# A change to a kernel

A Trainium2 kernel in raw Bass for eight cores. Each change is traced through the code before it is run; then its result is given, and at the end why.

## The inputs

From the reference program:

~~~python
D_MODEL = 2048
BATCH = 16
SEQ = 256
DEPTH = 1
DEC_BATCH = 4
DEC_SEQ = 2048
PAST_LEN = 256
GRID_W = 64
ATT_HEAD_DIM = 64
V_HEAD_DIM = 2 * ATT_HEAD_DIM
ATT_WIDTH = D_MODEL // 2
N_ATT_HEADS = ATT_WIDTH // V_HEAD_DIM
QK_WIDTH = N_ATT_HEADS * 2 * ATT_HEAD_DIM
SGU_WIDTH = D_MODEL // 2
SGU_GROUP_DIM = 128
N_SGU_GROUPS = SGU_WIDTH // SGU_GROUP_DIM
CHUNK = 128
MIX_WIDTH = ATT_WIDTH + SGU_WIDTH
IN_WIDTH = 2 * QK_WIDTH + ATT_WIDTH + 2 * SGU_WIDTH
D_FF = 4 * D_MODEL
Q_BLOCK = 128
ROPE_BASE = 10000.0
EPS = 1e-6
kernel_name = "hybrid_diffattn_sgu_dit_step"
def setup_inputs(seed: int = 0) -> dict:
    key = jax.random.key(seed)
    ks = jax.random.split(key, 24)
    f32 = jnp.float32
    nrm = lambda k, s, sc: jax.random.normal(k, s, f32) * sc
    L, D = DEPTH, D_MODEL
    return {
        "x_prompt": nrm(ks[0], (BATCH, SEQ, D), 1.0),
        "x_sample": nrm(ks[1], (DEC_BATCH, DEC_SEQ, D), 1.0),
        "cache_k": nrm(ks[2], (DEC_BATCH, L, PAST_LEN, N_ATT_HEADS, 2, ATT_HEAD_DIM), 1.0),
        "cache_v": nrm(ks[3], (DEC_BATCH, L, PAST_LEN, N_ATT_HEADS, V_HEAD_DIM), 1.0),
        "c": nrm(ks[4], (DEC_BATCH, D), 1.0),
        "c_ctx": nrm(ks[5], (D,), 1.0),
        "w_ada": nrm(ks[6], (L, D, 6 * D), 0.5 * D ** -0.5),
        "b_ada": nrm(ks[7], (L, 6 * D), 0.02),
        "norm1_w": 1.0 + nrm(ks[8], (L, D), 0.02),
        "norm2_w": 1.0 + nrm(ks[9], (L, D), 0.02),
        "w_in": nrm(ks[10], (L, D, IN_WIDTH), D ** -0.5),
        "q_norm_w": 1.0 + nrm(ks[11], (L, ATT_HEAD_DIM), 0.02),
        "k_norm_w": 1.0 + nrm(ks[12], (L, ATT_HEAD_DIM), 0.02),
        "lambda_q1": nrm(ks[13], (L, ATT_HEAD_DIM), 0.1),
        "lambda_k1": nrm(ks[14], (L, ATT_HEAD_DIM), 0.1),
        "lambda_q2": nrm(ks[15], (L, ATT_HEAD_DIM), 0.1),
        "lambda_k2": nrm(ks[16], (L, ATT_HEAD_DIM), 0.1),
        "subln_w": 1.0 + nrm(ks[17], (L, V_HEAD_DIM), 0.02),
        "sgu_norm_w": 1.0 + nrm(ks[18], (L, SGU_WIDTH), 0.02),
        "w_s": nrm(ks[19], (L, N_SGU_GROUPS, CHUNK, CHUNK), CHUNK ** -0.5),
        "b_s": 1.0 + nrm(ks[20], (L, N_SGU_GROUPS, CHUNK), 0.01),
        "w_o": nrm(ks[21], (L, MIX_WIDTH, D), MIX_WIDTH ** -0.5),
        "w_ff1": nrm(ks[22], (L, D, D_FF), D ** -0.5),
        "w_ff2": nrm(ks[23], (L, D_FF, D), D_FF ** -0.5),
    }
~~~

## The kernel

This version passes the check below. Parts that the changes do not touch are left out, as marked.

~~~python
import heapq
import math
from collections import deque
import numpy as np
import concourse.bass as bass
import concourse.mybir as mybir
from concourse.bass_utils import run_bass_kernel_spmd
F32 = mybir.dt.float32
BF16 = mybir.dt.bfloat16
AF = mybir.ActivationFunctionType
ALU = mybir.AluOpType
AX = mybir.AxisListType
D = 2048
# ... lines 14 to 17 left out
K = 1024
SB = 16512
# ... lines 20 to 30 left out
LAT = {"pe": 330.0, "act": 200.0, "dve": 150.0, "pool": 200.0}
class Node:
    __slots__ = ("eng", "dma", "sem", "val", "snap")
class Ev:
    __slots__ = ("done", "cbs")
    def __init__(self):
        self.done = False
        self.cbs = []
    def then(self, f):
        if self.done:
            f()
        else:
            self.cbs.append(f)
    def fire(self):
        self.done = True
        cbs, self.cbs = self.cbs, []
        for f in cbs:
            f()
class Pool:
    def __init__(self, S, items=()):
        self.S = S
# ... lines 52 to 54 left out
    def give(self, x):
        for r in self.want:
            if r[0] == "fix" and x in r[2]:
                r[2].discard(x)
                if not r[2]:
                    self.want.remove(r)
                    self.S.wake(r[3], None)
                return
        self.free.append(x)
        self.serve()
# ... lines 65 to 90 left out
class Sched:
    def __init__(self, nc):
        self.nc = nc
        self.eng = {"pe": nc.tensor, "act": nc.scalar, "dve": nc.vector, "pool": nc.gpsimd, "sp": nc.sync}
# ... lines 95 to 103 left out
        self.bank = [dict() for _ in range(8)]
# ... lines 105 to 110 left out
        self.seq = 0
# ... lines 112 to 121 left out
    def sbuf(self, name, shape, dt, off):
        h = self.nc.alloc_sbuf_tensor_at(name, list(shape), dt, offset=off)
        a = h[:]
        size = 2 if dt == BF16 else 4
        row = int(np.prod(shape[1:]))
        assert off % 32 == 0 and off + row * size <= SBEND, (name, off)
        self.tens[a.tensor.name] = ("s", off, row, size)
        return a
# ... lines 130 to 140 left out
        key = (ap.tensor.name, ap.offset, ap.ap)
# ... lines 142 to 162 left out
    def add(self, eng, fn, reads=(), writes=(), key=None, dr=(), dw=()):
        dma = key is not None
        deps = set()
        sr, sw, banks = [], [], set()
# ... lines 167 to 209 left out
        if dma and key in self.dlast:
# ... lines 211 to 231 left out
        wl = list(waits.items())
# ... lines 233 to 241 left out
        nd.eng = eng
# ... lines 243 to 279 left out
    def post(self, eng, cost, emit, lat, mode=None, nbytes=0, prio=None):
        ev = Ev()
        self.seq += 1
        heapq.heappush(self.q[eng], (self.prio if prio is None else prio, self.seq, ev, cost, emit, lat, mode, nbytes))
        self.backlog[eng] += cost
        self.at(0, lambda: self.dispatch(eng))
        return ev
# ... lines 287 to 289 left out
        _, _, ev, cost, emit, lat, mode, nbytes = heapq.heappop(self.q[eng])
# ... lines 291 to 335 left out
    def spawn(self, gen, prio):
        th = Thread()
        th.gen, th.prio, th.end = gen, prio, Ev()
        self.live += 1
        self.wake(th, None)
        return th.end
# ... lines 342 to 371 left out
            def one():
                n[0] -= 1
                if n[0] == 0:
                    self.wake(th, None)
# ... lines 376 to 384 left out
    def pick(self, costs):
        return min(costs, key=lambda e: max(self.until[e], self.now) + self.backlog[e] + costs[e])
    def is_ps(self, ap):
        return self.tens[ap.tensor.name][0] == "p"
    def mm(self, ops, mode="full", cost=None, prio=None):
        def fn(e):
            for o, l, r, st, sp in ops:
                ins = e.matmul(o, lhsT=l, rhs=r, start=st, stop=sp, skip_group_check=True)
            return ins
        if cost is None:
            cost = sum(count(o[2]) / 2.4 + 2.5 for o in ops) * 1.01
        return self.post("pe", cost, lambda: self.add("pe", fn, reads=[x for o in ops for x in (o[1], o[2])],
                                                      writes=[o[0] for o in ops]), LAT["pe"], mode=mode, prio=prio)
    def tr(self, ops, ident):
        def fn(e):
            for o, i in ops:
                ins = e.transpose(o, i, ident)
            return ins
        return self.post("pe", 57.0 * len(ops), lambda: self.add("pe", fn, reads=[o[1] for o in ops] + [ident],
                                                                 writes=[o[0] for o in ops]), LAT["pe"], mode="full")
    def cact(self, n, aps=0, accum=False):
        return (170 if n > 64 else 205) + 0.833 * n + 93 * aps + (190 if accum else 0)
    def cdve(self, aps, n, two=False, scal=0, accum=False):
# ... lines 408 to 416 left out
    def act(self, out, in_, func, bias=0.0, scale=1.0, accum=None):
        rd = [in_] + [x for x in (bias, scale) if not isinstance(x, float)]
        kw = {} if accum is None else {"accum_out": accum}
        return self.post("act", self.cact(count(in_), len(rd) - 1, accum is not None), lambda: self.add(
            "act", lambda e: e.activation(out=out, in_=in_, func=func, bias=bias, scale=scale, **kw),
            reads=rd, writes=[out] + ([accum] if accum is not None else [])), LAT["act"])
    def acts(self, ops, cost, table=()):
# ... lines 424 to 434 left out
    def tt(self, out, a, b, op, eng="dve"):
        if eng == "any":
            eng = self.pick({"dve": self.cdve((out, a, b), count(a), two=True), "pool": 150 + 2.5 * count(a)})
        cost = self.cdve((out, a, b), count(a), two=True) if eng == "dve" else 150 + 2.5 * count(a)
        return self.post(eng, cost, lambda: self.add(eng, lambda e: e.tensor_tensor(out=out, in0=a, in1=b, op=op),
                                                     reads=[a, b], writes=[out]), LAT[eng])
    def ts(self, out, a, s1, s2, op0, op1=ALU.bypass):
        rd = [a] + [x for x in (s1, s2) if x is not None and not isinstance(x, float)]
        kw = {} if s2 is None else {"op1": op1}
        return self.post("dve", self.cdve((out, a), count(a), scal=len(rd) - 1), lambda: self.add(
            "dve", lambda e: e.tensor_scalar(out=out, in0=a, scalar1=s1, scalar2=s2, op0=op0, **kw), reads=rd, writes=[out]), LAT["dve"])
    def affine(self, out, a, scale, bias):
        n = count(a)
        e = self.pick({"act": self.cact(n, 2 if bias is not None and scale is not None else 1), "dve": self.cdve((out, a), n, scal=2)})
        if scale is None:
            if e == "act":
                return self.act(out, a, AF.Identity, bias=bias)
            return self.ts(out, a, bias, None, ALU.add)
        if e == "act":
            if bias is None:
                return self.act(out, a, AF.Copy, scale=scale)
            return self.act(out, a, AF.Identity, bias=bias, scale=scale)
# ... lines 457 to 462 stand in the diff
        return self.post("dve", (140 + count(a)) / 0.96 + (85 if accum is not None else 0), lambda: self.add(
            "dve", lambda e: e.scalar_tensor_tensor(out=out, in0=a, scalar=s, in1=b, op0=op0, op1=op1, **kw),
            reads=rd, writes=[out] + ([accum] if accum is not None else [])), LAT["dve"])
    def copy(self, out, a, eng="any"):
        if eng == "any":
            eng = self.pick({"act": self.cact(count(a)), "dve": self.cdve((out, a), count(a))})
        if eng == "act":
            return self.act(out, a, AF.Copy)
        return self.post("dve", self.cdve((out, a), count(a)), lambda: self.add(
            "dve", lambda e: e.tensor_copy(out=out, in_=a), reads=[a], writes=[out]), LAT["dve"])
# ... lines 473 to 479 left out
    def load(self, out, src, key, cast=False, dr=(), prio=None, parts=1):
        if parts > 1:
# ... lines 482 to 484 left out
            def one():
                left[0] -= 1
                if not left[0]:
                    ev.fire()
# ... lines 489 to 491 left out
        eng = "pool" if cast else "sp"
# ... lines 493 to 495 left out
    def store(self, dst, in_, key, dw=(), prio=None, rows=128):
        nb = rows * count(in_) * (2 if in_.dtype == BF16 else 4)
        return self.post("sp", 450.0, lambda: self.add(
            "sp", lambda e: e.dma_start(out=dst, in_=in_), reads=[in_], key=key, dw=dw), 0, nbytes=nb, prio=prio)
    def turn(self, out, in_, key, sbuf_src=True, dr=(), prio=None):
        n = count(out)
        return self.post("sp", 300.0 + 1.7 * n, lambda: self.add(
            "sp", lambda e: e.dma_start_transpose(out=out, in_=in_), reads=[in_] if sbuf_src else [], writes=[out], key=key, dr=dr),
            0, nbytes=n * 256 * 2, prio=prio)
# ... lines 505 to 509 left out
def count(ap):
    return int(np.prod([n for _, n in ap.ap[1:]]))
def bview(ap, dims):
    return bass.AP(ap.tensor, ap.offset, [list(ap.ap[0])] + [list(d) for d in dims])
def flat(ap):
    n = len(ap.shape)
    if n == 2:
        return ap
    names = "abcd"[:n - 1]
    return ap.rearrange("p %s -> p (%s)" % (" ".join(names), " ".join(names)))
def build_program():
    nc = bass.Bass("TRN2", target_bir_lowering=False)
    def din(name, shape):
        return nc.dram_tensor(name, list(shape), F32, kind="ExternalInput").ap()
    def dout(name, shape):
        return nc.dram_tensor(name, list(shape), F32, kind="ExternalOutput").ap()
# ... lines 526 to 528 left out
    wa0 = din("wa0", [8, 128, 8192]); wa1 = din("wa1", [32, 128, 4096])
    bcol = din("bcol", [128, 4, 16, 2]); brow = din("brow", [16, 16, 32])
    nwc = din("nwc", [128, 2, 16, 2])
    wqkv = din("wqkv", [12, 128, 4096])
    wg = din("wg", [4, 128, 4096]); wu = din("wu", [8, 128, 2048]); wo = din("wo", [4, 128, 8192])
    wf1 = din("wf1", [32, 128, 4096]); wf2 = din("wf2", [32, 128, 4096])
    qkw = din("qkw", [128, 4, 64]); lamv = din("lamv", [128, 4, 64])
    sublnw = din("sublnw", [128, 128]); sgunw = din("sgunw", [128, 8])
# ... lines 537 to 544 left out
    def xrows(tt):
        return xp[tt * 128:(tt + 1) * 128, :] if tt < 4 else xs[(tt - 4) * 128:(tt - 3) * 128, :]
    def yrows(tt):
        return yp[tt * 128:(tt + 1) * 128, :] if tt < 4 else ys[(tt - 4) * 128:(tt - 3) * 128, :]
    S = Sched(nc)
    PS = S.psum("ps")
    PSB = PS.bitcast(BF16)
    banks = Pool(S, range(8))
    def bank(j):
        return PS[:, j * 512:(j + 1) * 512]
    def bank16(j):
        return PSB[:, j * 1024:(j + 1) * 1024]
# ... lines 557 to 562 left out
    identb = const("identb", [128, 128], BF16)
    scT = const("scT", [128, 16, 32], BF16)
    A1 = const("A1", [128, 16, 2]); S1 = const("S1", [128, 16, 2])
    A2 = const("A2", [128, 16, 2]); S2 = const("S2", [128, 16, 2])
    nw_t = const("nw_t", [128, 2, 16, 2]); bcol_t = const("bcol_t", [128, 4, 16, 2])
    sel_t = const("sel_t", [128, 2]); subw = const("subw", [128, 128]); sgw = const("sgw", [128, 8])
    qkw_t = const("qkw_t", [128, 4, 64])
    neglam = const("neglam", [128, 1]); epsc = const("epsc", [128, 1])
    gp = const("gp", [16, 4, 32])
    gsts = Pool(S, [const("gst%d" % i, [16, 32]) for i in range(2)])
    brs = [const("br%d" % i, [16, 32]) for i in range(2)]
    stats = Pool(S, [const("st%d" % i, [128, 8]) for i in range(24)])
    modc = const("modc", [128, 4, 2])
    assert o[0] <= 6 * K, o[0]
    cosq = S.sbuf("cosq", [128, 8, 64], BF16, SB + 6 * K); sinq = S.sbuf("sinq", [128, 8, 64], BF16, SB + 7 * K)
# ... lines 578 to 588 stand in the diff
    KT, QT, VV = [], [], []
    for i in range(2):
        b = b0 + i * SLOT
        KT.append(S.sbuf("KT%d" % i, [128, 22, 2, 128], BF16, b))
        QT.append(S.sbuf("QT%d" % i, [128, 12, 2, 128], BF16, b + 11264))
        VV.append(S.sbuf("VV%d" % i, [128, 22, 2, 130], BF16, b + 11264 + 6144))
    slot1 = b0 + SLOT
    z1 = b0 + 2 * SLOT
    p1 = z1 + 16 * K
    sqs = Pool(S, [S.sbuf("sq%d" % i, [128, 512], F32, z1 + i * 2048) for i in range(2)])
# ... lines 599 to 604 stand in the diff
    Ps = Pool(S)
    modl = S.sbuf("modl", [128, 256], F32, p1 + 12 * K)
# ... lines 607 to 623 stand in the diff
    def link(op, ev):
        op.then(ev.fire)
# ... lines 626 to 660 stand in the diff
        a = S.memset(scT, 0.0)
        yield S.act(cE_t, cT_t, AF.Exp, scale=-1.0)
        yield S.act(cE_t, cE_t, AF.Ln, bias=1.0)
# ... lines 664 to 686 stand in the diff
        yield ops + [ld]
        yield [S.tt(dst.rearrange("p t (h d) -> p t h d", h=2), bview(tab[:, 0, 0:1], ((32, n), (0, 2), (1, 32))),
                    bview(qkw_t[:, w, 0:1], ((0, n), (32, 2), (1, 32))), ALU.mult) for dst, n, w in ((cosk, 16, 2), (cosq, 8, 0))]
        yield S.load(tab, rsin, "tab", cast=False)
        for dst, n, w in ((sink, 16, 3), (sinq, 8, 1)):
            for hf in range(2):
                done.append(S.stt(dst[:, :, hf * 32:hf * 32 + 32], tab[:, 0:n, :], 2.0 * hf - 1.0,
                                  qkw_t[:, w:w + 1, hf * 32:hf * 32 + 32].to_broadcast([128, n, 32]), ALU.mult, ALU.mult))
        done.append(S.ts(subw, subw, 1.0 - LAM_INIT, None, ALU.mult))
        yield [S.tt(lam_p[:, j, :], lam_t[:, 2 * j, :], lam_t[:, 2 * j + 1, :], ALU.mult) for j in range(2)]
        st = yield stats
        yield S.red(st[:, 0:2], lam_p)
        yield S.act(st[:, 2:4], st[:, 0:2], AF.Exp)
        yield S.tt(neglam, st[:, 3:4], st[:, 2:3], ALU.subtract)
        yield S.ts(neglam, neglam, -LAM_INIT, None, ALU.add)
# ... lines 702 to 709 stand in the diff
        yield S.mm([(b[:, i * 2:i * 2 + 2], mod[:, i * 128:(i + 1) * 128], sel_t, i == 0, i == m - 1) for i in range(m)],
                   mode="f32", cost=110.0 * m)
        src = b[:, 0:2 * m].rearrange("p (k r) -> p k r", r=2)
        bc = bcol_t[:, 2 * which + ch, k0:k0 + m, :]
        A, B = (A1, S1) if which == 0 else (A2, S2)
        if ch == 0:
            yield S.tt(B[:, k0:k0 + m, :], src, bc, ALU.add)
        else:
            yield S.tt(modc[:, 0:m, :], src, bc, ALU.add)
            yield S.stt(A[:, k0:k0 + m, :], modc[:, 0:m, :], 1.0, nw_t[:, which, k0:k0 + m, :], ALU.add, ALU.mult)
    def ada0():
        yield [sc_ev, const_ev]
        for u in range(8):
# ... lines 723 to 731 stand in the diff
            if u % 2 == 1:
                mod_ev[u // 2].fire()
# ... lines 734 to 745 stand in the diff
    def early_tile(tt):
        yield [xnev[tt], ident_ev]
        src = xn[xnbuf[tt]]
        last = []
        for q in range(2):
            j = yield banks
            yield S.tr([(bank16(j)[:, i * 128:(i + 1) * 128], src[:, (q * 8 + i) * 128:(q * 8 + i + 1) * 128]) for i in range(8)], identb)
            c = S.copy(hT[:, q * 8:q * 8 + 8, tt * 128:(tt + 1) * 128], bank16(j).rearrange("p (k t) -> p k t", k=8))
            c.then(lambda j=j: banks.give(j))
            last.append(c)
# ... lines 756 to 790 stand in the diff
    QTev = [evs(6) for _ in range(4)]
    VVev = [evs(11) for _ in range(4)]
    proj_end, att_end, sc_end, av_done = evs(4), evs(5), evs(5), evs(5)
    outs = [t2s] + [t3s] * 3
    chains = {p: [] for p in range(4)}
    for e in (att_end, sc_end, av_done):
        e[4].fire()
    def chain_qk(b, kind, t0, p, op):
# ... lines 799 to 815 stand in the diff
        yield S.red(st, g8(sq))
# ... lines 817 to 831 stand in the diff
                    ops.append(S.tt(bview(kf[:, hf * 16:hf * 16 + 1], ((64, 8), (32, 2), (1, 16))),
# ... lines 833 to 856 stand in the diff
        ct, sn = (cosq, sinq) if kind == "q" else (cosk, sink)
        ops = [S.tt(bview(t1, ((256, 2), (64, 4), (1, 64))), bview(zn, ((256, 2), (64, 4), (1, 64))),
                    bview(ct[:, ti, :], ((64, 2), (0, 4), (1, 64))), ALU.mult, eng="any" if PO else "dve")]
        d3 = ((256, 2), (64, 4), (1, 32))
        for hf in range(2):
# ... lines 862 to 872 stand in the diff
        s = p % 2
        yield [op, att_end[p - 2 if p >= 2 else 4]]
        dst = VV[s][:, t0:t0 + 2, :, 0:128]
        v4 = lambda a: a.rearrange("p (t h d) -> p t h d", t=2, h=2)
        sv_rows = sv[t0 * 128:(t0 + 2) * 128, p * 256:(p + 1) * 256].rearrange("(t p) n -> p t n", p=128) if t0 < 4 else None
        if t0 < 4:
            vf = yield outs[p]
            yield S.copy(vf, bank(b))
            banks.give(b)
            yield S.copy(dst, v4(vf))
        else:
            yield S.copy(dst, v4(bank(b)))
            banks.give(b)
        VVev[p][t0 // 2].fire()
        if t0 < 4:
            S.store(sv_rows, vf.rearrange("p (t n) -> p t n", t=2), "sk").then(lambda: S.at(STORE_SLACK if p else 0.0, lambda: outs[p].give(vf)))
# ... lines 889 to 894 stand in the diff
                              "cv%d" % t, cast=True))
        kj = yield krs
        ops.append(S.load(kr[kj].rearrange("p (t n) -> p t n", t=2), ck[:, p * 256:(p + 1) * 256].rearrange("(t p) n -> p t n", p=128),
                          "ck", cast=True))
        yield ops
        VVev[p][10].fire()
        yield S.turn(KT[s][:, 20:22].rearrange("p t h n -> p (t h) n"), kr[kj], "kr%d" % kj)
        krs.give(kj)
        KTev[p][10].fire()
    def spawn_chain(b, kind, t0, p, op):
        g = chain_v(b, t0, p, op) if kind == "v" else chain_qk(b, kind, t0, p, op)
        chains[p].append(S.spawn(g, CH if p == 0 else 22))
    def proj_bank(W, kind, t0, p):
        b = yield banks
        for i in range(2):
            for k0 in range(0, 16, 4):
                op = S.mm([(bank(b)[:, i * 256:(i + 1) * 256], hts(kc, t0 + i), W[:, kc, :], kc == 0, kc == 15) for kc in range(k0, k0 + 4)])
# ... lines 912 to 967 stand in the diff
    ada_end, ada_mm_end = Ev(), Ev()
    def ada1():
        def row_sums(c, u, stores):
            yield stores
            yield gtok
            b = brs[u % 2]
            yield [S.load(b, brow[:, c * 8 + u, :], "br%d" % (u % 2)), S.load(gp, bass.AP(gpart.tensor, (c * 8 + u) * 2048, [[32, 16], [512, 4], [1, 32]]), "gp", dr=[("gp", c, u, r) for r in range(2)])]
            yield ROW_SLACK
            gst = yield gsts
            yield S.red(gst, bview(gp, ((1, 32), (32, 4))))
# ... lines 978 to 984 left out
        def tiles(i0, i1, w, name, m):
            nxt = S.load(flat(w), wa1[i0], name, cast=True, parts=4)
            for i in range(i0, i1):
# ... lines 988 to 991 left out
                j = yield banks
                yield ada_mm(w, bank(j), 256)
                if i < i1 - 1:
                    nxt = S.load(flat(w), wa1[i + 1], name, cast=True, parts=4)
                yield S.copy(m, bank(j)[:, 0:256])
                if chunk < 2:
                    yield from ada_cols(m, bank(j), 256, chunk, u * 2, 1)
                    banks.give(j)
                else:
                    banks.give(j)
# ... lines 1002 to 1008 stand in the diff
        ada_end.fire()
        yield wo_end
        yield h2raw
        yield from tiles(24, 32, g2w, "g2w", modf)
        yield ends
        link(gate_load(1, g2_t), g2_ev)
    att_ev = [evs(8) for _ in range(6)]
    Stok, Otok = Pool(S, [0]), Pool(S, [0])
    O = [bank(4), bank(5)]
    def finalize(h, q0, op):
        yield op
        st = yield stats
# ... lines 1021 to 1034 left out
        t0 = q0 // 128
# ... lines 1036 to 1039 left out
    def attention(p):
# ... lines 1041 to 1047 left out
        items = []
# ... lines 1049 to 1101 left out
            def one():
                left[0] -= 1
                if left[0] == 0:
                    Stok.give(0)
# ... lines 1106 to 1159 left out
        for n, (nb, t0) in enumerate(GORD):
# ... lines 1161 to 1182 left out
        ops = [S.load(flat(bs_t), bsb, "bsb")]
# ... lines 1184 to 1280 left out
        for tt in range(12):
# ... lines 1282 to 1287 left out
        for tt in range(12):
# ... lines 1289 to 1304 left out
        for tt in range(12):
# ... lines 1306 to 1331 left out
        st = yield stats
        sto = link(S.store(x1d[tt], xw[b], "x1d%d" % b, dw=[("x1", tt)]), x1_ev[tt])
        yield S.act(xm[j], xw[b], AF.Square, accum=st[:, 0:1])
# ... lines 1335 to 1375 left out
    def ff():
# ... lines 1377 to 1410 left out
        for rd in range(8):
            if rd == 0:
                seq = [(j, f, tb) for j in (0, 1) for f in range(2) for tb in (0, 1)] + [(j, f, 2) for j in (0, 1) for f in range(2)]
                seq += [(j, f, tb) for j in (2, 3) for f in range(2) for tb in range(3)]
            else:
                seq = [(j, f, tb) for j in range(4) for f in range(2) for tb in range(3)]
            last = {u[0]: i for i, u in enumerate(seq)}
            a_ev = {}
            for i, (j, f, tb) in enumerate(seq):
                k = ("1", rd, j)
                yield [wf_ev[k]] + ([h2_ev[tb]] if rd == 0 else [])
                W = wf_t[wfbuf[k]].rearrange("p (k n) -> p k n", k=16)
# ... lines 1423 to 1427 left out
                if last[j] == i:
                    op.then(lent[k].fire if k in lent else lambda k=k: wfs.give(wfbuf[k]))
            for nb in range(4):
                k = ("2", rd, nb)
                yield wf_ev[k]
                W = wf_t[wfbuf[k]].rearrange("p (k n) -> p k n", k=8)
                for tt in range(12):
                    if nb == 0 and tt % 4 == 0:
                        yield [a_ev[fc, tt // 4] for fc in range(8)]
                    b = yield banks
                    op = S.mm([(bank(b), aT[:, fc, tt * 128:(tt + 1) * 128], W[:, fc, :], fc == 0, fc == 7) for fc in range(8)])
# ... lines 1439 to 1457 stand in the diff
    for p in range(1, 4):
        S.spawn(proj(p), 30)
    for p in range(4):
        S.spawn(attention(p), 10)
    S.spawn(gates(), 32)
    S.spawn(small_loads(), 17)
# ... lines 1464 to 1474 left out
    S.wait_all_stores([k for k in S.dlast if k[:3] == "acc" or k[:2] == "sk"])
# ... lines 1476 to 1491 left out
def kernel(x_prompt, x_sample, cache_k, cache_v, c, c_ctx, w_ada, b_ada, norm1_w, norm2_w, w_in,
# ... lines 1493 to 1503 left out
    wa0 = np.stack([x for b in range(4) for x in (a_sc1[b], a_sh1[b])])
    wa1 = np.concatenate([_pack(wa[:, ch * D:(ch + 1) * D], 256) for ch in (3, 4, 2, 5)])
    qkv = [_pack(dperm(win[:, 0:1024]), 256), _pack(dperm(win[:, 1024:2048]), 256), _pack(win[:, 2048:3072], 256)]
# ... lines 1507 to 1549 left out
    outs = res.results
# ... lines 1551 to 1561 left out
~~~

## The check

Each version is built for the chip and then run in the instruction-level simulator with its race detector on. The run must end, and the outputs must be finite and agree with the reference within bounds. A version can fail by a data race, a semaphore race, a deadlock, NaN or inf, wrong values, a read of memory that it has not written, or a refusal by the build. The simulator fills memory that was never written with NaN and refuses most reads of bytes that still belong to an earlier tile.

## Change 1, to the kernel above

~~~diff
--- before.py
+++ after.py
@@ -457,6 +457,15 @@
         if bias is None:
             return self.ts(out, a, scale, None, ALU.mult)
         return self.ts(out, a, scale, bias, ALU.mult, ALU.add)
+    def scale(self, out, a, s):
+        n = count(a)
+        e = self.pick({"act": self.cact(n, 1), "dve": self.cdve((out, a), n, scal=1), "pool": 150 + 0.9 * n})
+        if e == "act":
+            return self.act(out, a, AF.Copy, scale=s)
+        if e == "dve":
+            return self.ts(out, a, s, None, ALU.mult)
+        return self.post("pool", 150 + 0.9 * n, lambda: self.add(
+            "pool", lambda e: e.tensor_scalar(out=out, in0=a, scalar1=s, scalar2=None, op0=ALU.mult), reads=[a, s], writes=[out]), LAT["pool"])
     def stt(self, out, a, s, b, op0, op1, accum=None):
         rd = [a, b] + ([s] if not isinstance(s, float) else [])
         kw = {} if accum is None else {"accum_out": accum}
@@ -578,11 +587,11 @@
     cosk = S.sbuf("cosk", [128, 16, 64], BF16, SB + 8 * K); sink = S.sbuf("sink", [128, 16, 64], BF16, SB + 10 * K)
     hT = S.sbuf("hT", [128, 16, NTOK], BF16, SB + 14 * K)
     h2T = hT
-    hO = S.sbuf("hO", [128, 16, 1024], BF16, SB + 62 * K)
+    hO = S.sbuf("hO", [128, 4, 16, 256], BF16, SB + 62 * K)
     def hts(kc, tt, n=1):
         if tt < 12:
             return hT[:, kc, tt * 128:(tt + n) * 128]
-        return hO[:, kc, (tt - 12) * 128:(tt - 12 + n) * 128]
+        return hO[:, (tt - 12) // 2, kc, (tt % 2) * 128:(tt % 2 + n) * 128]
     wring = [S.sbuf("wr%d" % i, [128, 16, 256], BF16, SB + (94 + 8 * i) * K) for i in range(3)]
     SLOT = 28864
     b0 = SB + 118 * K
@@ -599,6 +608,7 @@
     t1s = Pool(S, [S.sbuf("t1", [128, 512], F32, z1 + 4096)])
     t2s = Pool(S, [S.sbuf("t2", [128, 512], F32, z1 + 6144)])
     t3s = Pool(S, [S.sbuf("t3", [128, 512], F32, SB + 12 * K)])
+    t12 = Pool(S, [S.sbuf("t12_%d" % i, [128, 512], F32, z1 + 4096 + 2048 * i) for i in range(2)])
     kr = [S.sbuf("kr%d" % i, [128, 512], BF16, z1 + 8192 + i * 1024) for i in range(8)]
     krs = Pool(S, range(8))
     Pt = [S.sbuf("P%d" % i, [128, 2, 1024], BF16, p1 + i * 4096) for i in range(3)]
@@ -607,17 +617,32 @@
     ots = Pool(S, [S.sbuf("ot%d" % i, [128, 256], F32, p1 + (13 + i) * K) for i in range(2)])
     on = [S.sbuf("on%d" % i, [128, 256], BF16, p1 + 15 * K + i * 512) for i in range(4)]
     ons = Pool(S, range(4))
-    ada = [S.sbuf("ada%d" % i, [128, 16, 512], BF16, b) for i, b in enumerate((SB + 62 * K, SB + 78 * K, b0))]
-    adas = Pool(S, range(3))
-    xt = [S.sbuf("xt%d" % i, [128, D], F32, b) for i, b in enumerate((p1, p1 + 8 * K, slot1))]
-    xts = Pool(S, range(3))
-    xn = [S.sbuf("xn%d" % i, [128, D], BF16, slot1 + (8 + 4 * i) * K) for i in range(5)]
-    xns = Pool(S, range(5))
+    NPART = 6
+    ada = [S.sbuf("ada%d" % i, [128, 4, 512], BF16, b0 + i * 4 * K) for i in range(NPART)]
+    adas = Pool(S, range(NPART))
+    xt = [S.sbuf("xt%d" % i, [128, D], F32, b) for i, b in enumerate((SB + 86 * K, SB + 78 * K, slot1 + 17408, z1 + 4 * K, p1, p1 + 8 * K))]
+    xts = Pool(S, range(4))
+    xta, xtb, xtp = Pool(S), Pool(S), Pool(S)
+    xpool = [xts] * 12 + [xta, xtb, xta, xtb, xtb, xta, xta, xtp]
+    xn = [S.sbuf("xn%d" % i, [128, D], BF16, slot1 + i * 4 * K) for i in (2, 3, 0, 1)]
+    xns, xno = Pool(S, range(4)), Pool(S)
     mod0 = S.sbuf("mod0", [128, 512], F32, z1)
     cT_t = S.sbuf("cT_t", [128, 16, 2], F32, z1 + 2048)
     cE_t = S.sbuf("cE_t", [128, 16, 2], F32, z1 + 2048 + 128)
     lam_t = S.sbuf("lam_t", [128, 4, 64], F32, z1 + 2304)
     lam_p = S.sbuf("lam_p", [128, 2, 64], F32, z1 + 3328)
+    slices = [S.sbuf("wsl%d" % i, [128, 4, 256], BF16, b0 + 24 * K + i * 2048) for i in range(2)]
+    slcs = Pool(S, range(2))
+    OWN = range(0, 12, 2)
+    VU = [(1, "v", t) for t in (4, 6, 8, 10, 0, 2)] + [(0, "v", t) for t in OWN]
+    KU = [(0, "k", t) for t in (4, 6, 8, 10, 0, 2)] + [(0, "q", t) for t in (4, 6, 0, 2, 8, 10)]
+    where = {u: SB + (78 * K + i * 2048 if i < 4 else 62 * K + (i - 4) * 2048) for i, u in enumerate(VU)}
+    for i, u in enumerate(KU):
+        where[u] = p1 + i * 2048 if i < 8 else slot1 + (i - 8) * 2048
+    LATE = VU[:4] + KU[8:]
+    KN = KU
+    acc1 = {k: S.sbuf("ac_%d%s%d" % k, [128, 512], F32, b) for k, b in where.items()}
+    drained = {k: Ev() for k in where}
     tab = S.sbuf("tab", [128, 16, 32], F32, SB + 12 * K)
     def evs(n):
         return [Ev() for _ in range(n)]
@@ -626,35 +651,51 @@
         return op
     def rsqrt(out, in_, scale):
         return S.acts([(out, in_, AF.Ln, epsc[:, 0:1], scale), (out, out, AF.Exp, 0.0, -0.5)], 480.0)
-    EARLY = 6
     PO, RP, CH, NX, EG = 1, 20, 20, 18, 11
-    ada_ev, xev, xnev, raw_ev = [evs(4) for _ in range(8)], evs(20), evs(20), evs(EARLY)
-    mod_ev, h_ev = evs(4), evs(4)
+    ada_ev, xev, xnev, raw_ev = [evs(4) for _ in range(8)], evs(20), evs(20), evs(12)
+    mod_ev, h_ev = evs(4), [evs(3) for _ in range(4)]
     sc_ev, ident_ev, const_ev, tab_ev, lam_ev = Ev(), Ev(), Ev(), Ev(), Ev()
-    group_ev = {}
-    W0 = {k: Ev() for k in "qkv"}
+    own_x, ho_free, slot1_ev, wr2_ev, ada_out = Ev(), evs(4), Ev(), Ev(), Ev()
+    group_ev = {t: Ev() for t in range(12, 20, 2)}
+    W0 = {(k, b): Ev() for k in ("k0", "v0", "q0", "v1") for b in range(4)}
+    W0s = {}
     xbuf, xnbuf = {}, {}
+    adabuf = {}
     def loads0():
         def ada_load(u):
-            j = yield adas
-            adabuf[u] = j
             for i in range(4):
-                c = slice(i * 2048, (i + 1) * 2048)
-                link(S.load(flat(ada[j])[:, c], wa0[u][:, c], "big%d_%d" % (j, i), cast=True), ada_ev[u][i])
-        def w_load(i):
-            link(S.load(flat(wring[i]), wqkv[i], "wr%d" % i, cast=True, parts=4), W0["qkv"[i]])
-        yield from ada_load(0)
+                j = yield adas
+                adabuf[u, i] = j
+                link(S.load(flat(ada[j]), wa0[u][:, i * 2048:(i + 1) * 2048], "ad%d" % j, cast=True), ada_ev[u][i])
+        def w_load(k, b):
+            c = slice(b * 1024, (b + 1) * 1024)
+            src = wqkv[3 * int(k[1]) + "qkv".index(k[0])][:, c]
+            if k != "q0":
+                i = ("k0", "v0", "v1").index(k)
+                W0s[k, b] = wring[i][:, 4 * b:4 * b + 4, :], None
+                link(S.load(flat(wring[i])[:, c], src, "wr%d_%d" % (i, b), cast=True), W0[k, b])
+            else:
+                j = yield slcs
+                W0s[k, b] = slices[j], j
+                link(S.load(flat(slices[j]), src, "wsl%d" % j, cast=True), W0[k, b])
         link(S.load(identb, ident, "ident", cast=True), ident_ev)
-        yield from ada_load(1)
-        w_load(0)
-        yield from ada_load(2)
-        w_load(1)
-        for u in range(3, 8):
-            yield from ada_load(u)
-        adabuf_ev.fire()
-        w_load(2)
-    adabuf = {}
-    adabuf_ev = Ev()
+        plan = ["x0", "x1", "a0", "x2", "x3", "a1", "v0", "k0", "q0", "x4", "x5", "x6", "x7", "v1", "x8", "x9", "x10", "x11"]
+        for b in range(4):
+            for it in plan if b == 0 else ["a%d" % (2 * b), "a%d" % (2 * b + 1), "v1", "v0", "k0", "q0"]:
+                if it[0] == "x":
+                    yield from x_load(int(it[1:]), xts)
+                elif it[0] == "a":
+                    yield from ada_load(int(it[1:]))
+                else:
+                    yield from w_load(it, b)
+        ada_out.fire()
+        for tt in range(12, 20):
+            yield from x_load(tt, xpool[tt])
+    def x_load(tt, pool):
+        j = yield pool
+        xbuf[tt] = j
+        q = tt >= 2
+        link(S.load(xt[j], xrows(tt), "x%s%d" % ("q" if q else "", j), cast=q), xev[tt])
     def loads1():
         yield link(S.load(cT_t, cT, "cT"), Ev())
         S.memset(epsc, EPS)
@@ -664,23 +705,30 @@
         yield [a, S.act(cE_t, cE_t, AF.Exp, scale=-1.0)]
         yield link(S.tt(scT[:, :, 0:2], cT_t, cE_t, ALU.mult), sc_ev)
     def x_loads():
-        def one(tt):
-            j = yield xts
-            xbuf[tt] = j
-            q = tt >= EARLY
-            link(S.load(xt[j], xrows(tt), "x%s%d" % ("q" if q else "", j), cast=q), xev[tt])
-        for tt in range(2):
-            yield from one(tt)
         yield [S.load(bcol_t, bcol, "bcol"), S.load(nw_t, nwc, "nwc"), S.load(sel_t, selsum, "sel")]
         const_ev.fire()
-        for tt in range(2, EARLY):
-            yield from one(tt)
-        ops = [S.load(qkw_t, qkw, "qkw"), S.load(lam_t, lamv, "lamv"), S.load(subw, sublnw, "subw"), S.load(sgw, sgunw, "sgw"),
-               ]
+        yield xev[11]
+        ops = [S.load(qkw_t, qkw, "qkw"), S.load(lam_t, lamv, "lamv"), S.load(subw, sublnw, "subw"), S.load(sgw, sgunw, "sgw")]
         S.spawn(tables(ops), 28)
-        yield adabuf_ev
-        for tt in range(EARLY, 20):
-            yield from one(tt)
+        yield xnev[:12]
+        S.spawn(staging(), 12)
+        yield raw_ev
+        xno.give(0)
+        xno.give(1)
+        own_x.fire()
+    def staging():
+        xta.give(0)
+        yield [drained[k] for k in VU[:4]]
+        xtb.give(1)
+        yield [drained[k] for k in KU[:4]]
+        xtp.give(4)
+        yield [drained[k] for k in KU[4:8]]
+        xtp.give(5)
+        yield [drained[k] for k in KU[8:]]
+        xno.give(2)
+        xno.give(3)
+        yield xnev[12:20] + [group_ev[18]]
+        slot1_ev.fire()
     def tables(ops):
         done = []
         ld = S.load(tab, rcos, "tab", cast=False)
@@ -702,8 +750,8 @@
         stats.give(st)
         yield done
         tab_ev.fire()
-    def ada_mm(W, b, n, ks=range(16)):
-        return S.mm([(b[32 * (kc % 4):32 * (kc % 4) + 32, 0:n], scT[:, kc, :], W[:, kc, :], kc < 4, kc >= 12) for kc in ks],
+    def ada_mm(W, b, n, ks=range(16), k0=0):
+        return S.mm([(b[32 * (kc % 4):32 * (kc % 4) + 32, 0:n], scT[:, kc, :], W[:, kc - k0, :], kc < 4, kc >= 12) for kc in ks],
                     mode="col", cost=0.108 * n * len(ks))
     def ada_cols(mod, b, n, ch, k0, which):
         m = n // 128
@@ -723,9 +771,9 @@
             j = yield banks
             for i in range(4):
                 yield ada_ev[u][i]
-                op = ada_mm(ada[adabuf[u]], bank(j), 512, range(4 * i, 4 * i + 4))
+                op = ada_mm(ada[adabuf[u, i]], bank(j), 512, range(4 * i, 4 * i + 4), 4 * i)
+                op.then(lambda u=u, i=i: adas.give(adabuf[u, i]))
             yield op
-            adas.give(adabuf[u])
             yield S.copy(mod0, bank(j))
             yield from ada_cols(mod0, bank(j), 512, 1 if u % 2 == 0 else 0, (u // 2) * 4, 0)
             banks.give(j)
@@ -734,12 +782,15 @@
     def norm_x(tt):
         yield xev[tt]
         b = xbuf[tt]
-        j = yield xns
+        j = yield xns if tt < 12 else xno
         st = yield stats
         yield S.act(xn[j], xt[b], AF.Square, accum=st[:, 0:1])
         yield rsqrt(st[:, 1:2], st[:, 0:1], 1.0 / D)
-        yield S.affine(xn[j], xt[b], st[:, 1:2], None)
-        xts.give(b)
+        if tt >= 12:
+            yield S.scale(xn[j], xt[b], st[:, 1:2])
+        else:
+            yield S.affine(xn[j], xt[b], st[:, 1:2], None)
+        xpool[tt].give(b)
         stats.give(st)
         xnbuf[tt] = j
         xnev[tt].fire()
@@ -756,35 +807,33 @@
         xns.give(xnbuf[tt])
         yield last
         raw_ev[tt].fire()
-    def early_mod():
+    def early_mod(g):
         for b in range(4):
-            yield [mod_ev[b]] + raw_ev
-            ops = []
-            for t0, n, r in ((0, 4, 0), (4, EARLY - 4, 1)):
-                for kc in range(b * 4, b * 4 + 4):
-                    ops.append(S.affine(hts(kc, t0, n), hts(kc, t0, n), A1[:, kc, r:r + 1], S1[:, kc, r:r + 1]))
-            yield ops
-            h_ev[b].fire()
+            yield [mod_ev[b]] + raw_ev[4 * g:4 * g + 4]
+            r = 0 if g == 0 else 1
+            yield [S.affine(hts(kc, 4 * g, 4), hts(kc, 4 * g, 4), A1[:, kc, r:r + 1], S1[:, kc, r:r + 1]) for kc in range(b * 4, b * 4 + 4)]
+            h_ev[b][g].fire()
     def late_group(t0, n):
         yield xnev[t0:t0 + n] + [mod_ev[3]]
-        r = 0 if t0 < 4 else 1
         ends = []
+        m = 8 // n
         def out(j, k2, op):
             yield op
             ops = []
-            for kc in (2 * k2, 2 * k2 + 1):
-                c = (kc % 2) * n * 128
-                ops.append(S.affine(hts(kc, t0, n), bank16(j)[:, c:c + n * 128], A1[:, kc, r:r + 1], S1[:, kc, r:r + 1]))
+            for kc in range(m * k2, m * k2 + m):
+                c = (kc % m) * n * 128
+                ops.append(S.affine(hts(kc, t0, n), bank16(j)[:, c:c + n * 128], A1[:, kc, 1:2], S1[:, kc, 1:2]))
             yield ops
             banks.give(j)
-        for k2 in range(8):
+        yield ho_free[(t0 - 12) // 2]
+        for k2 in range(16 // m):
             j = yield banks
-            op = S.tr([(bank16(j)[:, (c * n + i) * 128:(c * n + i + 1) * 128], xn[xnbuf[t0 + i]][:, (2 * k2 + c) * 128:(2 * k2 + c + 1) * 128])
-                       for c in range(2) for i in range(n)], identb)
+            op = S.tr([(bank16(j)[:, (c * n + i) * 128:(c * n + i + 1) * 128], xn[xnbuf[t0 + i]][:, (m * k2 + c) * 128:(m * k2 + c + 1) * 128])
+                       for c in range(m) for i in range(n)], identb)
             ends.append(S.spawn(out(j, k2, op), EG))
         yield op
         for i in range(n):
-            xns.give(xnbuf[t0 + i])
+            xno.give(xnbuf[t0 + i])
         yield ends
         group_ev[t0].fire()
     KTev = [evs(11) for _ in range(4)]
@@ -799,17 +848,22 @@
         s = p % 2
         g8 = lambda a: a.rearrange("p (g d) -> p g d", d=64)
         yield op
-        z = bank(b)
+        key = (p, kind, t0)
+        kept = b is None
+        z = acc1[key] if kept else bank(b)
         sq = yield sqs
         st = yield stats
-        early = p > 0 and t0 >= 4
-        if p > 0 and t0 < 4:
+        early = kept or p > 0 and t0 >= 4
+        if kept:
+            yield S.act(sq, z, AF.Square)
+        elif p > 0 and t0 < 4:
             z = yield t1s
             yield [S.act(sq, bank(b), AF.Square), S.copy(z, bank(b))]
             banks.give(b)
         elif early:
             kj = yield krs
-            yield [S.act(sq, z, AF.Square), S.copy(kr[kj], z)]
+            zn = kr[kj]
+            yield [S.act(sq, z, AF.Square), S.copy(zn, z)]
             banks.give(b)
         else:
             yield S.act(sq, z, AF.Square)
@@ -817,15 +871,23 @@
         yield rsqrt(st, st, 1.0 / 64)
         rb = bview(st, ((1, 8), (0, 64)))
         if t0 < 4:
-            yield S.tt(g8(sq), g8(z), rb, ALU.mult)
-            if p > 0:
+            if kept:
+                sqs.give(sq)
+                yield S.tt(g8(z), g8(z), rb, ALU.mult)
+                sq = z
+            else:
+                yield S.tt(g8(sq), g8(z), rb, ALU.mult)
+            if kept:
+                pass
+            elif p > 0:
                 t1s.give(z)
             else:
                 banks.give(b)
             stats.give(st)
             kj = yield krs
+            zn = kr[kj]
             wi = 0 if kind == "q" else 2
-            ops = [S.tt(g8(kr[kj]), g8(sq), bview(qkw_t[:, wi, :], ((0, 8), (1, 64))), ALU.mult)]
+            ops = [S.tt(g8(zn), g8(sq), bview(qkw_t[:, wi, :], ((0, 8), (1, 64))), ALU.mult)]
             if kind == "k":
                 kf = yield outs[p]
                 for hf in range(2):
@@ -833,24 +895,49 @@
                                     bview(sq[:, hf * 32:hf * 32 + 1], ((64, 8), (16, 2), (1, 16))),
                                     bview(qkw_t[:, wi, hf * 32:hf * 32 + 1], ((0, 8), (16, 2), (1, 16))), ALU.mult))
             yield ops
-            sqs.give(sq)
+            if kept:
+                drained[key].fire()
+            else:
+                sqs.give(sq)
             if kind == "k":
                 S.store(sk[t0 * 128:(t0 + 2) * 128, p * 256:(p + 1) * 256].rearrange("(t p) n -> p t n", p=128),
                         kf.rearrange("p (t n) -> p t n", t=2), "sk").then(lambda: S.at(STORE_SLACK if p else 0.0, lambda: outs[p].give(kf)))
         else:
             sqs.give(sq)
-            if not early:
+            if kept:
                 kj = yield krs
-                yield S.tt(g8(kr[kj]), g8(z), rb, ALU.mult)
-                banks.give(b)
-            yield S.spawn(rope(kr[kj], kind, t0 - 4, rb if early else None), 23 if p else RP + (1 if kind == 'q' else 0))
+                out = kr[kj]
+                yield S.spawn(rope_in(z, kind, t0 - 4, rb, out, drained[key]), 18.4 + 0.1 * KU.index(key))
+                zn = out
+            else:
+                if not early:
+                    kj = yield krs
+                    zn = kr[kj]
+                    yield S.tt(g8(zn), g8(z), rb, ALU.mult)
+                    banks.give(b)
+                yield S.spawn(rope(zn, kind, t0 - 4, rb if early else None), 23 if p else RP + (1 if kind == 'q' else 0))
             stats.give(st)
         dst = QT[s] if kind == "q" else KT[s]
         yield att_end[p - 2 if p >= 2 else 4]
-        yield S.turn(dst[:, t0:t0 + 2].rearrange("p t h n -> p (t h) n"), kr[kj], "kr%d" % kj)
+        if p == 1:
+            yield slot1_ev
+        yield S.turn(dst[:, t0:t0 + 2].rearrange("p t h n -> p (t h) n"), zn, "kr%d" % kj)
         krs.give(kj)
         (QTev if kind == "q" else KTev)[p][t0 // 2].fire()
-    def rope(zn, kind, ti, rb=None):
+    def rope_in(z, kind, ti, rb, out, dead):
+        yield tab_ev
+        t2 = yield t12
+        ct, sn = (cosq, sinq) if kind == "q" else (cosk, sink)
+        d3 = ((256, 2), (64, 4), (1, 32))
+        yield [S.tt(bview(t2[:, hf * 32:hf * 32 + 1], d3), bview(z[:, 32 - hf * 32:33 - hf * 32], d3),
+                    bview(sn[:, ti, hf * 32:hf * 32 + 1], ((64, 2), (0, 4), (1, 32))), ALU.mult) for hf in range(2)]
+        z4 = bview(z, ((256, 2), (64, 4), (1, 64)))
+        yield S.tt(z4, z4, bview(ct[:, ti, :], ((64, 2), (0, 4), (1, 64))), ALU.mult, eng="pool")
+        yield S.tt(z, z, t2, ALU.add, eng="pool")
+        t12.give(t2)
+        yield S.tt(out.rearrange("p (g d) -> p g d", d=64), z.rearrange("p (g d) -> p g d", d=64), rb, ALU.mult)
+        dead.fire()
+    def rope(zn, kind, ti, rb=None, out=None, dead=None):
         yield tab_ev
         t1 = yield t1s
         t2 = yield t2s
@@ -862,11 +949,15 @@
             ops.append(S.tt(bview(t2[:, hf * 32:hf * 32 + 1], d3), bview(zn[:, 32 - hf * 32:33 - hf * 32], d3),
                             bview(sn[:, ti, hf * 32:hf * 32 + 1], ((64, 2), (0, 4), (1, 32))), ALU.mult))
         yield ops
+        if dead is not None:
+            dead.fire()
+        if out is None:
+            out = zn
         if rb is None:
-            yield S.tt(zn, t1, t2, ALU.add, eng="any")
+            yield S.tt(out, t1, t2, ALU.add, eng="any")
         else:
             yield S.tt(t1, t1, t2, ALU.add, eng="any")
-            yield S.tt(zn.rearrange("p (g d) -> p g d", d=64), t1.rearrange("p (g d) -> p g d", d=64), rb, ALU.mult)
+            yield S.tt(out.rearrange("p (g d) -> p g d", d=64), t1.rearrange("p (g d) -> p g d", d=64), rb, ALU.mult)
         t1s.give(t1)
         t2s.give(t2)
     def chain_v(b, t0, p, op):
@@ -889,6 +980,8 @@
     def cached(p):
         s = p % 2
         yield att_end[p - 2 if p >= 2 else 4]
+        if p == 1:
+            yield own_x
         ops = [S.memset(VV[s][:, :, :, 128:130], 1.0)]
         for t in range(2):
             ops.append(S.load(VV[s][:, 20 + t, :, 0:128], cv[t * 128:(t + 1) * 128, p * 256:(p + 1) * 256].rearrange("p (h d) -> p h d", d=128),
@@ -912,56 +1005,89 @@
         spawn_chain(b, kind, t0, p, op)
         return op
     w_free = Pool(S)
-    v0_end = Ev()
+    v_done = Ev()
+    def kept_bank(p, kind, t0, b, j, op):
+        key = (p, kind, t0)
+        a = acc1[key]
+        yield op
+        if b == 0:
+            yield S.copy(a, bank(j))
+            banks.give(j)
+        elif b < 3:
+            yield S.tt(a, a, bank(j), ALU.add)
+            banks.give(j)
+        elif kind != "v":
+            e = S.tt(a, a, bank(j), ALU.add)
+            e.then(lambda: banks.give(j))
+            chains[p].append(S.spawn(chain_qk(None, kind, t0, p, e), 18.5 + 0.1 * KU.index(key)))
+        else:
+            dst = VV[p][:, t0:t0 + 2, :, 0:128]
+            v4 = lambda x: x.rearrange("p (t h d) -> p t h d", t=2, h=2)
+            if t0 < 4:
+                vf = yield outs[p]
+                yield S.tt(vf, a, bank(j), ALU.add)
+                banks.give(j)
+                drained[key].fire()
+                yield S.copy(dst, v4(vf))
+                S.store(sv[t0 * 128:(t0 + 2) * 128, p * 256:(p + 1) * 256].rearrange("(t p) n -> p t n", p=128),
+                        vf.rearrange("p (t n) -> p t n", t=2), "sk").then(lambda: outs[p].give(vf))
+            else:
+                yield S.tt(dst, v4(a), v4(bank(j)), ALU.add)
+                banks.give(j)
+                drained[key].fire()
+            VVev[p][t0 // 2].fire()
     def proj0():
-        first = []
         for b in range(4):
-            yield [h_ev[b], W0["q"], W0["k"]]
             if b == 0:
-                for t0 in range(0, EARLY, 2):
-                    for k in range(2):
-                        j = yield banks
-                        first.append((j, k, t0))
-            for j, k, t0 in first:
-                op = S.mm([(bank(j)[:, i * 256:(i + 1) * 256], hts(kc, t0 + i), wring[k][:, kc, :], b == 0 and kc == 0 and i == 0, kc == 15)
-                           for i in range(2) for kc in range(b * 4, b * 4 + 4)])
-                if b == 3:
-                    spawn_chain(j, "qk"[k], t0, 0, op)
-        yield W0["v"]
-        chains[0].append(S.spawn(cached(0), 21))
-        for t0 in range(0, EARLY, 2):
-            yield from proj_bank(wring[2], "v", t0, 0)
-        for t0 in range(EARLY, 20, 2):
-            g = max(x for x in group_ev if x <= t0)
-            yield group_ev[g]
-            for k, kind in enumerate("qkv"):
-                if kind == "q" and t0 >= 12:
-                    continue
-                op = yield from proj_bank(wring[k], kind, t0, 0)
-                if kind == "q" and t0 == 10:
-                    op.then(lambda: w_free.give(0))
-                if kind == "k" and t0 == 18:
-                    op.then(lambda: w_free.give(1))
-        op.then(v0_end.fire)
+                seq = [(int(k[1]), k[0], t) for g in range(3) for k in ("k0", "q0", "v0", "v1") for t in (4 * g, 4 * g + 2)]
+                seq = [x for x in seq if x not in LATE] + LATE
+            else:
+                seq = VU + KU
+            for n, u in enumerate(seq):
+                p, kind, t0 = u
+                k = "%s%d" % (kind, p)
+                yield [h_ev[b][t0 // 4], W0[k, b]] + ([own_x] if b == 0 and u in LATE else [])
+                j = yield banks
+                W, sl = W0s[k, b]
+                op = S.mm([(bank(j)[:, i * 256:(i + 1) * 256], hts(kc, t0 + i), W[:, kc - 4 * b, :], kc == 4 * b, kc == 4 * b + 3)
+                           for i in range(2) for kc in range(4 * b, 4 * b + 4)])
+                S.spawn(kept_bank(p, kind, t0, b, j, op), 13)
+                if sl is not None and not any(x[1] == "q" for x in seq[n + 1:]):
+                    op.then(lambda sl=sl: slcs.give(sl))
+        op.then(lambda: chains[0].append(S.spawn(cached(0), 21)))
+        for t0 in range(12, 20, 2):
+            yield group_ev[t0]
+            for i, kv in enumerate(((0, "k"), (0, "v"), (1, "v"))):
+                op = yield from proj_bank(wring[i], kv[1], t0, kv[0])
+                if t0 == 18:
+                    op.then(lambda i=i: w_free.give(i) if i < 2 else v_done.fire())
         op.then(proj_end[0].fire)
+    def half_free(h):
+        yield [drained[k] for k in VU[4 * h + 4:4 * h + 8]] if h < 2 else xnev[12:17] if h == 2 else xnev[12:19]
+        ho_free[h].fire()
     ORD = "kqv"
     wev = {}
-    blocks = [(p, k) for p in range(1, 4) for k in ORD] + [(4, k) for k in range(4)]
+    blocks = [(1, "k"), (1, "q")] + [(p, k) for p in range(2, 4) for k in ORD] + [(4, k) for k in range(4)]
     for k in blocks:
         wev[k] = Ev()
     wslot = {}
     def w_loads():
+        def one(p, k, j):
+            wslot[p, k] = j
+            link(S.load(flat(wring[j]), wg[k] if p == 4 else wqkv[3 * p + "qkv".index(k)], "wr%d" % j, cast=True, parts=4), wev[p, k])
         for p, k in blocks:
             j = yield w_free
-            wslot[p, k] = j
-            link(S.load(flat(wring[j]), wg[k] if p == 4 else wqkv[3 * p + "qkv".index(k)], "wr%d" % j, cast=True, parts=4), wev[p, k])
+            one(p, k, j)
     def proj(p):
         yield [proj_end[p - 1]]
         chains[p].append(S.spawn(cached(p), 21))
         for k in ORD:
+            if (p, k) not in wev:
+                continue
             yield wev[p, k]
             j = wslot[p, k]
-            for t0 in (0, 4, 6, 2, 8, 10) + (() if k == "q" else (12, 14, 16, 18)):
+            seq = (0, 4, 6, 2, 8, 10) + (() if k == "q" else (12, 14, 16, 18))
+            for t0 in seq:
                 op = yield from proj_bank(wring[j], k, t0, p)
             op.then(lambda j=j: w_free.give(j))
         op.then(proj_end[p].fire)
@@ -1002,7 +1128,7 @@
                     stores = [S.store(gpart[chunk - 2, u, :, r, :], m[r::32, :], "gp%d" % r, dw=[("gp", chunk - 2, u, r)], rows=4) for r in range(2)]
                     ends.append(S.spawn(row_sums(chunk - 2, u, stores), 16))
                     yield stores
-        yield v0_end
+        yield v_done
         yield from tiles(0, 24, wring[2], "wr2", modl)
         ada_mm_end.fire()
         yield ends
@@ -1439,19 +1565,20 @@
                     S.spawn(out2(b, rd, nb, tt, op), 20)
                 op.then(lambda k=k: wfs.give(wfbuf[k]))
     nc.scalar.preload_act_table_set(LN_SET)
-    for g in (6, 8, 12, 16):
-        group_ev[g] = Ev()
     S.spawn(loads1(), 0)
     S.spawn(loads0(), 1)
     S.spawn(x_loads(), 2)
     S.spawn(ada0(), 3)
     for tt in range(20):
         S.spawn(norm_x(tt), NX)
-    for tt in range(EARLY):
+    for tt in range(12):
         S.spawn(early_tile(tt), 6)
-    S.spawn(early_mod(), 5)
-    for t0, n in ((6, 2), (8, 4), (12, 4), (16, 4)):
-        S.spawn(late_group(t0, n), 12)
+    for g in range(3):
+        S.spawn(early_mod(g), 5)
+    for t0 in range(12, 20, 2):
+        S.spawn(late_group(t0, 2), 12)
+    for h in range(4):
+        S.spawn(half_free(h), 12)
     S.spawn(proj0(), 14)
     S.spawn(w_loads(), 4)
     S.spawn(ada1(), 16)
~~~

### Trace

1. Hunks in order.
- `scale`: new helper; may place `tensor_scalar` on Pool.
- `hO` becomes `[128, 4, 16, 256]`; `hts` indexes it by tile pair.
- `t12`: two fp32 tiles at z1+4096 and z1+6144.
- `ada` becomes six 4 KiB parts; `xt` six buffers; `xn` four; `slices`, `acc1`, `where`, `drained` are new.
- `loads0`, `x_loads`, `staging`: new load plan with gates `own_x`, `slot1_ev`, `ho_free`.
- `ada_mm` takes `k0`; `ada0` frees each part after its matmuls.
- `early_mod(g)`, `late_group`: groups of four and of two tiles.
- `chain_qk`: a `kept` path reads `acc1`; `rope_in` is new.
- `kept_bank`, `proj0`: four K blocks summed in SBUF.
- `w_loads`, `proj`, `tiles`, spawns: follow the new units.

2. `scale` on Pool: input `xt`, scalar `st`, output `xn` are all SBUF, which GpSimd may use. PSUM is not touched. Closed.

3. Does `hts` match `late_group`? For tt=12, n=2: `hO[:, 0, kc, 0:256]`. For tt=13: pair 0, columns 128:256. For tt=19: pair 3, 128:256. With n=2, m=4; bank columns run to (3*2+1+1)*128=1024 bf16, one 2 KiB bank. Last k2=3 gives kc 12..15. Closed.

4. Space: hO is 4*16*256*2 = 32 KiB, 62K to 94K, as before. `xt[2]` spans slot1+17408 to slot1+25600, under 28864. The top remains `on` at p1+17K, unchanged. The slices end at b0+28K = 28672, under 28864.

5. PSUM flags in `proj0`: the start is `kc == 4*b` for each i, with i outer. At b=1, i=0: kc 4 starts and 7 ends; then i=1 starts at kc 4. The Trainium skill's PSUM page says `first_mm` clears bits of the whole bank but not data. The i=0 half is finished, so nothing is lost. The block sum goes to `acc1` by copy at b=0 and add at b=1, 2, and is consumed at b=3. Closed.

6. Do `acc1` tiles meet live buffers? VU[0:4] lie at 78K..86K, on `xt[1]`; KU[8:12] at slot1..+8K, on `xn[2]`, `xn[3]`. Both sets are `LATE`, gated at b=0 by `own_x`, which follows `raw_ev` for tiles 0..11. VU[4:12] lie at 62K..78K, on nothing early. KU[0:8] occupy p1..p1+16K; `xt[4]` and `xt[5]` are not in `xts` and `xtp` gives them only after `drained`. Those gates close it.

7. Are hO quarters free when written? Quarter 0 (62K..70K) waits VU[4:8] drained; quarter 1 VU[8:12]; quarter 2 (`xt[1]`) waits `xnev[12:17]`, covering 13, 15, 16; quarter 3 (`xt[0]`) waits `xnev[12:19]`, covering 12, 14, 17, 18. Closed.

8. Deadlock? `xno` has two buffers at first; tiles 12 and 13 take them, `late_group(12)` returns them after its transposes, then 14 and 15. Loads issue in tile order. `ho_free[0]` needs only VU[4:8] at b=3, which do not depend on groups. Slices: two; the b=0 one is returned after the last q unit, before b=2 needs it. No cycle appears.

9. At b=3 the p=0 v results go to `VV[0]` from b0+17408; tiles up to 11 end at 17408+12*520 = 23648. The ada parts overlap there, but `h_ev[3]` needs `mod_ev[3]`, after all ada matmuls. The slices start at 24576. Closed.

10. Which pools own z1+4096..z1+8191? `t1s` holds z1+4096, `t2s` holds z1+6144, and `t12` holds both again. `Pool` here is a free list of objects; the printed `give` compares items only, so holding a `t12` tile does not block a `t1s` or `t2s` taker. `outs = [t2s] + [t3s] * 3` makes `t2s` also the output stage for p=0.

11. Can the takers overlap in time? At b=3, KU runs k4, k6, k8, k10, k0, k2, q4, q6, ... The first four go to `rope_in`: two DVE products write `t2`, then a Pool multiply on z, then a Pool add reads `t2`. Each Pool op is costed 150+2.5*512 = 1430 ns, so a `t2` tile is live for about 3 µs and more behind a queue. One unit's matmuls cost 8*109 ns, about 0.9 µs. So `rope_in` for k4..k10 backs up on Pool, about 11 µs of work, with both `t12` tiles busy.

12. Meanwhile k0 reaches `kf = yield outs[p]`, i.e. `t2s`, about 4 µs after k4, and its two DVE `S.tt` write z1+6144. No line between makes k0 await a `t12` tile. If the second `rope_in` has written its products there and its Pool add is pending, the add reads k0's normalized keys instead.
The reverse also exists: a `rope_in` product can issue between the `kf` writes and the `sk` store's issue, so `sk` would carry rope products.

13. A second meeting: after KU, `proj_bank(..., "k", 12, 0)` spawns a `chain_qk` with `kept` false and p=0, which calls `rope` with `t1s` and `t2s`. Its matmuls take about 3.5 µs. Eight `rope_in` calls (k4..k10, q4, q6, q8, q10) need about 23 µs of Pool time, while the b=3 KU matmuls plus k12 take near 14 µs. Tail `rope_in` units can still hold z1+4096 or z1+6144 when `rope` writes `t1` and `t2`. Priorities 19.5 against 20 order only operations already queued together; they do not reserve memory.

14. Is it a data race rather than wrong values? `Sched.sbuf` records offset and size, and `add` gathers dependencies from `reads` and `writes`; the range comparison lines are left out. The kernel aliases many names already, as `ada` over KT, so ordering by bytes is its design. Ordered overwrites then give finite wrong operands, not a race. All bytes are written, so no NaN follows.

15. Other shared place: `t3s` at SB+12K over `tab`, used by (1,"v",0) at b=3 without `tab_ev`. `tables` starts after `xev[11]` in block 0, three weight blocks earlier, so likely finished; possible but weak. `modl` over KU[6] is similarly separated by the late groups.

16. Ranking: the double ownership of z1+4096..8191 in steps 12 and 13 comes first; nothing printed excludes it, and the Pool backlog makes overlap probable. It would corrupt some rotated q or k rows, or an `sk` output. It depends on the build-time timing, so a pass remains possible. The forecast is finite wrong values.

Verdict before the run: it gives wrong values (chance of passing: 30 in 100).

### Result

The version read memory that it had not written, or went out of bounds.

~~~text
RuntimeError: Attempt to read data for sbuf tensor t12_0_107 (id: 70) accessed memory that's potentially conflicting with
  - t1_104 (line 123, 
~~~

## Trying a fix

Steps 10 and 13 found it: the message, cut after "(line 123, ", names t12_0 (id 70) and t1, both at z1+4096. The repair needs one owner per tile, so `rope_in` draws on `t1s` and `t2s`. Step 15's `t3s` over `tab` gets a `tab_ev` gate.

~~~diff
--- before.py
+++ after.py
@@ -609,5 +609,4 @@
     t2s = Pool(S, [S.sbuf("t2", [128, 512], F32, z1 + 6144)])
     t3s = Pool(S, [S.sbuf("t3", [128, 512], F32, SB + 12 * K)])
-    t12 = Pool(S, [S.sbuf("t12_%d" % i, [128, 512], F32, z1 + 4096 + 2048 * i) for i in range(2)])
     kr = [S.sbuf("kr%d" % i, [128, 512], BF16, z1 + 8192 + i * 1024) for i in range(8)]
     krs = Pool(S, range(8))
@@ -927,5 +926,6 @@
     def rope_in(z, kind, ti, rb, out, dead):
         yield tab_ev
-        t2 = yield t12
+        own = (t1s, t2s)[ti // 2 % 2]
+        t2 = yield own
         ct, sn = (cosq, sinq) if kind == "q" else (cosk, sink)
         d3 = ((256, 2), (64, 4), (1, 32))
@@ -935,5 +935,5 @@
         yield S.tt(z4, z4, bview(ct[:, ti, :], ((64, 2), (0, 4), (1, 64))), ALU.mult, eng="pool")
         yield S.tt(z, z, t2, ALU.add, eng="pool")
-        t12.give(t2)
+        own.give(t2)
         yield S.tt(out.rearrange("p (g d) -> p g d", d=64), z.rearrange("p (g d) -> p g d", d=64), rb, ALU.mult)
         dead.fire()
@@ -1047,5 +1047,5 @@
                 p, kind, t0 = u
                 k = "%s%d" % (kind, p)
-                yield [h_ev[b][t0 // 4], W0[k, b]] + ([own_x] if b == 0 and u in LATE else [])
+                yield [h_ev[b][t0 // 4], W0[k, b]] + ([own_x] if b == 0 and u in LATE else []) + ([tab_ev] if b == 3 else [])
                 j = yield banks
                 W, sl = W0s[k, b]
~~~

Each tile now has one free list, shared by `rope_in`, `rope`, the copies and the output stage. `rope_in` holds one tile and asks for no other, so no circular wait forms; `tables` needs no bank or projection, so the `tab_ev` gate at b=3 should clear, and it also keeps `sqs` off `lam_t` and `lam_p`. No space is added. The changed schedule may uncover another alias in left-out lines, which is the main risk. Chance of passing: 77 in 100.

The patched version passed the check.

The run confirms that with `t12` gone the version passes; it was not run on a chip. One free list per scratch tile cures the fault, and gives up `rope_in`'s free choice between two tiles. The `tab_ev` gate, not tested alone, orders more than needed: it holds every b=3 unit, the p=0 v units too. A narrower place is `kept_bank`, before `outs[p]` for p=1, though this leaves `lam_t` and `lam_p` open under `sqs`.

## Why change 1 failed

The rule comes from the stated check: most reads of bytes that still belong to an earlier tile are refused. Here the read was made under the name `t12_0`, and the message gives `t1` as the tile that it conflicts with. The message as printed does not show which instruction wrote `t1`, so the writer is inferred from the code. Before the change, `t1s` and `t2s` were the only free lists that the rotation and the chains used for these two addresses, so a holder kept others out.

By the code, a chip would add `t1`'s data to z and produce wrong rotated rows, if the write falls in that window (not run on a chip).

The trace in hindsight. Steps 10 to 13 reached the cause; step 13 fits the reported pair, while step 12 concerns `t12_1` and `t2`. The class went wrong in step 14: "Ordered overwrites then give finite wrong operands". It asked about races and NaN only, and passed over the check's own sentence that most reads of bytes belonging to an earlier tile are refused. Such a refusal stops the run before any output is compared. Different names over the same bytes, `t12_%d` against `t1` and `t2`, together with the write before the read that steps 12 and 13 argue for, pointed to that refusal.

Step 10 also left out a third owner: `xt[3]` at `z1 + 4 * K` covers both tiles. It is closed, since `xts` serves tiles below 12 only and block 0 of `proj0` needs all twelve in `hT` before any block 3 unit.

The recounted costs hold: 1430 ns per Pool op, about 23 µs for eight calls, against about 14 µs of matmuls.

Step 12's `t2` overlap is removed by the same repair. Step 15's `t3s` over `tab` is ordered in the patched version by the `tab_ev` gate. No run showed a fault there, so the pass does not prove that the gate was needed.

To carry over. When a change adds a second free list over addresses that an existing list already hands out, check whether holders from both can be live at once. If they can, and a write under one name falls between a write and a read under the other, this simulator refuses most such reads before any comparison of values.
